# A change to a kernel

A Trainium2 kernel in Tile. Each change is traced through the code before it is run; then its result is given, and at the end why.

## The inputs

From the reference program:

~~~python
D_MODEL = 1024
BATCH = 1
SEQ = 512
DEPTH = 1
MIX_WIDTH = D_MODEL
SSD_WIDTH = MIX_WIDTH // 2
SSD_HEAD_DIM = 64
SSD_HEADS = SSD_WIDTH // SSD_HEAD_DIM
SSD_GROUPS = 2
SSD_STATE = 128
SSD_CONV = 4
SSD_CHUNK = 128
SSD_BC = SSD_GROUPS * SSD_STATE
CONV_CH = SSD_WIDTH + 2 * SSD_BC
S5_WIDTH = MIX_WIDTH - SSD_WIDTH
S5_GROUP_CH = 16
S5_GROUPS = S5_WIDTH // S5_GROUP_CH
S5_STATE = 64
IN_COLS = SSD_WIDTH + CONV_CH + SSD_HEADS + S5_WIDTH
D_FF = ((8 * D_MODEL // 3 + 255) // 256) * 256
N_MOD = 9
ALPHA = (2 * DEPTH) ** 0.25
BETA = (8 * DEPTH) ** -0.25
LN_EPS = 1e-5
kernel_name = 'hymba_ssd_s5_macaron_deepnorm'
~~~

The reference program's inputs, by name, type and shape:

~~~text
x: float32 [1, 512, 1024]
c: float32 [1, 1024]
w_ada: float32 [1, 1024, 9216]
b_ada: float32 [1, 9216]
ffn1_w1: float32 [1, 1024, 2816]
ffn1_w3: float32 [1, 1024, 2816]
ffn1_w2: float32 [1, 2816, 1024]
ln1_g: float32 [1, 1024]
ln1_b: float32 [1, 1024]
w_in: float32 [1, 1024, 2056]
conv_w: float32 [1, 4, 1024]
conv_b: float32 [1, 1024]
dt_bias: float32 [1, 8]
a_log: float32 [1, 8]
d_ssd: float32 [1, 8]
ssd_norm_w: float32 [1, 512]
s5_a_re: float32 [1, 32, 64]
s5_a_im: float32 [1, 32, 64]
s5_log_dt: float32 [1, 32]
s5_b_re: float32 [1, 32, 64, 16]
s5_b_im: float32 [1, 32, 64, 16]
s5_c_re: float32 [1, 32, 16, 64]
s5_c_im: float32 [1, 32, 16, 64]
s5_d: float32 [1, 512]
w_glu: float32 [1, 512, 512]
b_glu: float32 [1, 512]
w_out: float32 [1, 1024, 1024]
ln2_g: float32 [1, 1024]
ln2_b: float32 [1, 1024]
ffn2_w1: float32 [1, 1024, 2816]
ffn2_w3: float32 [1, 1024, 2816]
ffn2_w2: float32 [1, 2816, 1024]
ln3_g: float32 [1, 1024]
ln3_b: float32 [1, 1024]
~~~

## The kernel

This version passes the check below. Parts that the changes do not touch are left out, as marked.

~~~python
import math
from contextlib import ExitStack
import numpy as np
import concourse.bass as bass
import concourse.tile as tile
from concourse import mybir
from concourse.masks import make_identity
F32 = mybir.dt.float32
F32R = mybir.dt.float32r
BF16 = mybir.dt.bfloat16
I32 = mybir.dt.int32
AF = mybir.ActivationFunctionType
ALU = mybir.AluOpType
PSUM = bass.MemoryType.PSUM
ADD, SUB, MUL = ALU.add, ALU.subtract, ALU.mult
P = 128
S = 512
D = 1024
DFF = 2816
NF = DFF // P
KD = D // P
NT = S // P
ALPHA = 2.0 ** 0.25
EPS = 1e-5
NH = 8
NC = 4
COLS = (("ln1_g", 8), ("ln1_b", 8), ("ln2_g", 8), ("ln2_b", 8), ("conv_w", 32), ("conv_b", 8),
        ("ssd_norm_w", 4), ("b_glu", 4))
INS = ['x', 'c', 'w_ada', 'b_ada', 'ffn1_w1', 'ffn1_w3', 'ffn1_w2', 'ln1_g', 'ln1_b',
# ... lines 30 to 33 left out
def bc(ap, *dims):
    for axis, n in dims:
        ap = ap.unsqueeze(axis)
        shape = list(ap.shape)
        shape[axis] = n
        ap = ap.to_broadcast(shape)
    return ap
class Layer:
    def __init__(self, tc, ctx, ins, out):
# ... lines 43 to 46 left out
        pool = lambda name, bufs, **k: ctx.enter_context(tc.tile_pool(name=name, bufs=bufs, **k))
        self.cp = pool("const", 1)
        self.ps = pool("ps", 8, space=PSUM)
        self.raw = pool("raw", 4)
        self.wsp = pool("wsp", 4)
        self.resp = pool("res", 1)
        self.gates = pool("gates", 1)
        self.tmp = pool("tmp", 2)
        self.sm = pool("small", 2)
        self.wq, self.wr, self.wt, self.wi, self.we, self.wd = [], {}, {}, 0, 0, 0
        self.wlimit = 1 << 30
        self.early = 0
        self.later = []
        self.pin = False
    def nm(self, s):
        self.n += 1
        return f"{s}{self.n}"
    def bank(self, shape=None, dt=F32):
        return self.ps.tile(shape or [P, 512], dt, tag="ps", name=self.nm("ps"))
    def tt(self, out, a, b, op):
        self.nc.vector.tensor_tensor(out=out, in0=a, in1=b, op=op)
    def ts(self, out, a, s1, op0, s2=None, op1=None):
        if op1 is None:
            self.nc.vector.tensor_scalar(out=out, in0=a, scalar1=s1, scalar2=None, op0=op0)
        else:
            self.nc.vector.tensor_scalar(out=out, in0=a, scalar1=s1, scalar2=s2, op0=op0, op1=op1)
    def stt(self, out, a, s, b, op0, op1, **k):
        self.nc.vector.scalar_tensor_tensor(out=out, in0=a, scalar=s, in1=b, op0=op0, op1=op1, **k)
    def split(self, src, hi, lo, act=True, pin=False):
        keep = self.tc.keep_in_program_order if pin else lambda i: i
        if act:
            keep(self.nc.scalar.copy(out=hi, in_=src))
        else:
            keep(self.nc.vector.tensor_copy(hi, src))
        self.tt(lo, src, hi.bitcast(F32), SUB)
    def mm3(self, o, lh, ll, rh, rl, first, last):
        mm = self.nc.tensor.matmul
        mm(o, lh, rh, start=first, stop=False)
        mm(o, lh, rl, start=False, stop=False)
        self.last_mm = mm(o, ll, rh, start=False, stop=last)
    def load(self, src, shape, tag="raw", eng=None):
        t = self.raw.tile([P, 1024], F32, tag=tag, name=self.nm("raw"))
        n = int(np.prod(shape[1:]))
        v = t[:, :n]
        if len(shape) == 3:
            v = v.rearrange("p (a b) -> p a b", b=shape[2])
        (eng or self.nc.sync).dma_start(out=v, in_=src)
        return v
    def want(self, srcs, shape, alloc=None, scale=None):
        self.wq.append((srcs if isinstance(srcs, list) else [srcs], shape, alloc, scale))
    def wdma(self, i):
        while self.wd < min(len(self.wq), i):
            srcs, shape = self.wq[self.wd][:2]
            n = int(np.prod(shape[1:]))
            if self.wd < self.early:
                raw = self.accp.tile([P, 512], F32, tag="ew", bufs=8, name=self.nm("ew"))
            else:
                raw = self.raw.tile([P, 1024], F32, tag="raw", name=self.nm("raw"))
# ... lines 105 to 114 left out
    def wahead(self, i):
        self.wdma(i)
        while self.we < min(len(self.wq), self.wlimit, i):
            _, shape, alloc, scale = self.wq[self.we]
            raw = self.wr.pop(self.we)
            n = raw.shape[1]
            if alloc:
                hi, lo = alloc()
            else:
                hi = self.wsp.tile([P, 1024], F32R, tag="whi", name=self.nm("whi"))
                lo = self.wsp.tile([P, 1024], F32R, tag="wlo", name=self.nm("wlo"))
            view = lambda t: t[:, :n].rearrange("p (a b) -> p a b", b=shape[2])
            if scale is not None:
                self.tt(view(raw), view(raw), bc(scale(), (1, shape[1])), MUL)
            self.split(raw, hi[:, :n], lo[:, :n], self.we > 0, self.pin)
            self.wt[self.we] = (view(hi), view(lo))
            self.we += 1
    def wnext(self, ahead=2):
        i = self.wi
        self.wi += 1
        self.wahead(i + ahead + 1)
        self.wdma(i + ahead + 3)
        return self.wt.pop(i)
    def rsqrt(self, out, var, n):
        x = self.sm.tile([P, 16], F32, tag="rs_x", bufs=4, name=self.nm("rsx"))[:, :n]
        self.nc.gpsimd.tensor_scalar(out=x, in0=var, scalar1=EPS, scalar2=None, op0=ADD)
        self.nc.gpsimd.tensor_tensor(out=out, in0=x, in1=self.mhalf[:, :n], op=ALU.pow)
    def setup_consts(self):
        nc, cp, i = self.nc, self.cp, self.i
        self.ident = cp.tile([P, P], F32, name="ident")
        make_identity(nc, self.ident)
        self.ones = cp.tile([P, P], F32, name="ones")
        nc.vector.memset(self.ones, 1.0)
        self.onesr = cp.tile([P, P], F32R, name="onesr")
        nc.vector.tensor_copy(self.onesr, self.ones)
        self.mhalf = cp.tile([P, 2], F32, name="mhalf")
        nc.vector.memset(self.mhalf, -0.5)
        cc = self.tmp.tile([P, 8], F32, tag="t2", name="ccol")
        nc.scalar.dma_start(out=cc, in_=i['cT'])
        b_ada = cp.tile([P, 72], F32, name="b_ada")
        nc.scalar.dma_start(out=b_ada, in_=i['badaT'])
        self.cs = cp.tile([P, 8], F32, name="cs")
        nc.scalar.activation(self.cs, cc, AF.Silu)
        self.cs32 = cp.tile([P, 8, 32], F32, name="cs32")
        nc.scalar.activation(self.cs32, bc(cc, (2, 32)), AF.Silu)
        self.col = {"b_ada": b_ada}
    def setup_cols(self):
        cols = self.cp.tile([P, P], F32, name="cols")
        self.nc.sync.dma_start(out=cols[:, 0:80], in_=self.i['colsT'])
        r = 0
        for nm, n in COLS:
            self.col[nm] = cols[:, r:r + n]
            r += n
    def warm(self, n):
        ps = self.bank()
        for _ in range(n):
            self.nc.tensor.matmul(ps, self.onesr, bc(self.onesr, (1, 4)), start=True, stop=True)
    def ada_cols(self, ps, chunk):
        nc = self.nc
        sb = self.tmp.tile([P, 1024], F32, tag="t4", name=self.nm("modsb"))[:, :512]
        nc.scalar.copy(out=sb, in_=ps)
# ... lines 176 to 180 left out
        mc = self.cp.tile([P, 16], F32, tag=f"modc{chunk}", name=self.nm("modc"))
# ... lines 182 to 186 left out
    def ada_loads(self, src, n):
        ws = []
        g = 4 // n
        for k in range(0, KD, g):
            w = self.accp.tile([P, g, 2, n * P], F32, tag="ra", bufs=8, name=self.nm("ra"))
            self.nc.sync.dma_start(out=w, in_=src[:, k:k + g])
            ws.extend(w[:, a] for a in range(g))
        return ws
    def ada_first(self, k0, n, ws, mc, mid):
        nc = self.nc
        acc = self.accp.tile([P, 2, 2 * P], F32, tag="acc", bufs=1, name=self.nm("acc"))[:, :, :n * P]
# ... lines 198 to 202 left out
        bank = self.bank()
# ... lines 204 to 210 left out
        sb = self.tmp.tile([P, 256], F32, tag="t2", name=self.nm("modsb"))[:r, :]
        nc.scalar.copy(out=sb, in_=bank[:r, 0:256])
# ... lines 213 to 217 left out
        t = self.accp.tile([P, 2, 2], F32, tag="mct", bufs=2, name=self.nm("mct"))[:, :, :n]
        self.tt(t, ptv[:, :, 0], cut(self.b01), ADD)
        self.tt(cut(mc), ptv[:, :, 1], t, ADD)
    def ada_acc(self, chunk, box):
        nc = self.nc
        acc = self.accp.tile([P, D], F32, tag="acc", bufs=1, name=self.nm("acc"))
        for k in range(KD):
            w = self.accp.tile([P, D], F32, tag="ra", bufs=2, name=self.nm("ra"))
# ... lines 226 to 233 left out
            yield
    def ada_pair(self, chunk, res):
        nc = self.nc
        box = []
# ... lines 238 to 251 left out
    def ada_gate(self, chunk, fac, res):
        nc = self.nc
        row = self.gates.tile([P, D], F32, tag="gate", bufs=2, name=self.nm("gate"))
        nc.sync.dma_start(out=row, in_=self.i['b_ada'][0:1, chunk * D:(chunk + 1) * D].to_broadcast([P, D]))
        if fac != 1.0:
            self.ts(row, row, fac, MUL)
        box = []
        yield from self.ada_acc(chunk, box)
        hi, lo = [self.tmp.tile([P, D], F32R, tag="t4", name=self.nm("gs")) for _ in range(2)]
        self.split(box[0], hi, lo)
        yield
        yield
        for j in range(2):
            sl = slice(j * 512, (j + 1) * 512)
            ps = self.bank()
            nc.tensor.matmul(ps, self.onesr, hi[:, sl], start=True, stop=False)
            nc.tensor.matmul(ps, self.onesr, lo[:, sl], start=False, stop=True)
            self.stt(row[:, sl], ps, fac, row[:, sl], MUL, ADD)
        res.append(row)
        yield
    def row_load(self, pool, nm, tag):
        t = pool.tile([P, D], F32, tag=tag, name=self.nm("row"))
        self.nc.sync.dma_start(out=t, in_=self.i[nm][0:1, :].to_broadcast([P, D]))
        return t
    def to_h(self, hT, t, xn, G, B, parts=((0, 4), (4, 4)), act=3):
        nc = self.nc
        tf = self.tmp.tile([P, KD, P], F32, tag="t4", name=self.nm("tf"))
        for k0, n in parts:
# ... lines 280 to 283 left out
            for m in range(n):
                k = k0 + m
                if m < act:
                    nc.scalar.activation(tf[:, k, :], ps[:, m, :], AF.Identity,
                                         scale=G[:, k:k + 1], bias=B[:, k:k + 1])
                else:
                    self.ts(tf[:, k, :], ps[:, m, :], G[:, k:k + 1], MUL, B[:, k:k + 1], ADD)
            if isinstance(hT, list):
                for k in range(k0, k0 + n, 2):
                    o = hT[k // 2][:, t]
                    self.split(tf[:, k:k + 2, :], o[:, :, 0, :], o[:, :, 1, :])
            else:
                ks = slice(k0, k0 + n)
                self.split(tf[:, ks, :], hT[:, t, ks, 0, :], hT[:, t, ks, 1, :])
    def want_up(self, w, early=(), first=0, alloc=None):
        for f in range(NF):
            for j in range(2):
                if (f, j) not in early:
                    self.want(w[f][:, j], [P, KD, P], alloc if f < first else None)
    def want_up_early(self, w, early, parts):
        for k0, n in parts:
            for f in sorted(set(f for f, _ in early)):
                if (f, 1) in early:
                    self.want(w[f][:, :, k0:k0 + n], [P, 2 * n, P])
                else:
                    self.want(w[f][:, 0, k0:k0 + n], [P, n, P])
    def up_early(self, hT, part, early, pss):
        k0, n = part
        for f, j in early:
            if j == 0:
                hi, lo = self.wnext()
            if k0 == 0:
                pss[f, j] = self.bank()
            for k in range(n):
                self.mm3(pss[f, j], hi[:, n * j + k, :], lo[:, n * j + k, :], self.hk(hT, k0 + k, 0),
                         self.hk(hT, k0 + k, 1), k0 == 0 and k == 0, k0 + k == KD - 1)
            yield
    def glue(self, gp, g, f, pa, pb):
        nc = self.nc
        if f % 2 == 0:
            self.gt = gp.tile([P, 2, S], F32, tag="g", bufs=NF // 2, name=self.nm("g"))
        s = self.tmp.tile([P, 512], F32, tag="t2", name=self.nm("sl"))
        nc.scalar.activation(s, pa, AF.Silu)
        self.tt(self.gt[:, f % 2, :], s, pb, MUL)
        g.append(self.gt[:, f % 2, :])
    def hk(self, hT, k, n):
        return hT[k // 2][:, :, k % 2, n, :] if isinstance(hT, list) else hT[:, :, k, n, :]
    def up(self, hT, gp, g, f0, jobs, per, halves=0, late=None, done=None):
        if halves:
            ws = [(self.wnext(), self.wnext()) for _ in range(halves)]
            pss = [(self.bank(), self.bank()) for _ in range(halves)]
            for th in range(2):
                for (w, ps) in zip(ws, pss):
                    for j in range(2):
                        hi, lo = w[j]
                        o = ps[j][:, th * 256:th * 256 + 256]
                        for k in range(KD):
                            self.mm3(o, hi[:, k, :], lo[:, k, :], self.hk(hT, k, 0)[:, 2 * th:2 * th + 2],
                                     self.hk(hT, k, 1)[:, 2 * th:2 * th + 2], k == 0, k == KD - 1)
                        if j == 1:
                            self.flush(max(0, len(self.later) - 1), False)
            for ps in pss:
                self.glue(gp, g, f0, *ps)
                f0 += 1
        for f in range(f0, NF):
            pss = []
            for j in range(2):
                if done is not None and (f, j) == (f0, 0):
                    pss.append(done)
                    continue
                hi, lo = self.wnext()
                ps = self.bank()
                for k in range(KD):
                    self.mm3(ps, hi[:, k, :], lo[:, k, :], self.hk(hT, k, 0), self.hk(hT, k, 1),
                             k == 0, k == KD - 1)
                    if k % 4 == 3:
                        n = 2 * j + k // 4
                        part = lambda m: m * (n + 1) // 4 - m * n // 4
                        if n == 3:
                            self.glue(gp, g, f, pss[0], ps)
                        self.step(jobs, part(per))
                        if late and f >= late[2]:
                            self.step(late[0], part(late[1]))
                pss.append(ps)
    def flush(self, keep=0, after=True):
        with self.tc.high_priority(), ExitStack() as ctx:
            if after:
                ctx.enter_context(self.tc.issue_after(self.last_mm.ins))
            while len(self.later) > keep:
                self.later.pop(0)()
    def step(self, jobs, n):
        for _ in range(n):
            while jobs:
                try:
                    next(jobs[0])
                    break
                except StopIteration:
                    jobs.pop(0)
    def want_down(self, nk, w, gate=None, tail=0, alloc=None):
        for hf in range(2):
            sl = slice(hf * 512, hf * 512 + 512)
            for f0 in range(0, nk, 2):
                late = hf == 1 and f0 >= nk - 2 * tail
                self.want(w[f0 * P:(f0 + 2) * P, sl].rearrange("(a p) n -> p a n", p=P), [P, 2, 512],
                          alloc if late else None,
                          (lambda sl=sl: gate()[:, sl]) if gate and hf == 1 else None)
    def down(self, nk, getl, drain, tail, jobs=None, per=1):
        for hf in range(2):
            pss = [self.bank() for _ in range(NT)]
            held = []
            for f0 in range(0, nk, 2):
                wh, wl = self.wnext()
                for a in range(2):
                    f = f0 + a
                    lh, ll = getl(f)
                    if hf == 1 and f >= nk - tail:
                        held.append((f, lh, ll, wh[:, a, :], wl[:, a, :]))
                        continue
                    for t in range(NT):
                        sl = slice(t * P, (t + 1) * P)
                        self.mm3(pss[t], lh[:, sl], ll[:, sl], wh[:, a, :], wl[:, a, :],
                                 f == 0, f == nk - 1)
                    self.step(jobs, per)
            for t in range(NT):
                sl = slice(t * P, (t + 1) * P)
                for f, lh, ll, h, l in held:
                    self.mm3(pss[t], lh[:, sl], ll[:, sl], h, l, f == 0, f == nk - 1)
                self.flush(1)
                with self.tc.high_priority():
                    drain(t, hf, pss[t])
    def make_drain(self, res, gate, after, rows=None):
        stats = {}
        def drain(t, hf, ps):
            sl = slice(hf * 512, hf * 512 + 512)
            y = res[t][:, sl]
            if rows and hf == 1:
                self.stt(y, y, ALPHA, ps, MUL, ADD)
            else:
                tm = self.tmp.tile([P, 512], F32, tag="t2", name=self.nm("dr"))
                self.tt(tm, ps, gate()[:, sl], MUL)
                self.stt(y, y, ALPHA, tm, MUL, ADD)
            if hf == 0:
                stats[t] = self.sm.tile([P, 2, 6], F32, tag="st", bufs=4, name=self.nm("st"))
            self.nc.vector.bn_stats(stats[t][:, hf, :], y)
            if hf == 1:
                mv = self.sm.tile([P, 2], F32, tag="mv", bufs=4, name=self.nm("mv"))
                self.nc.vector.bn_aggr(mv, stats[t])
                rs = self.sm.tile([P, 1], F32, tag="rs", bufs=4, name=self.nm("rs"))
                self.rsqrt(rs, mv[:, 1:2], 1)
                if rows is None:
                    self.ts(res[t], res[t], mv[:, 0:1], SUB, rs, MUL)
                    self.later.append(lambda: after(t))
                else:
                    self.stt(res[t], res[t], mv[:, 0:1], rows[0], SUB, MUL)
                    for h in range(2):
                        sl = slice(h * 512, h * 512 + 512)
                        self.stt(res[t][:, sl], res[t][:, sl], rs, rows[1][:, sl], MUL, ADD)
                        after(t, sl)
        return drain
    def vexp(self, out, x, shape):
        mk = lambda n: self.pre.tile(shape, F32, tag="ve" + n, name=self.nm("ve"))
# ... lines 445 to 457 left out
        for last in (False, True):
# ... lines 459 to 464 left out
            ri = self.pre.tile(shape, I32, tag="vei", name=self.nm("vei"))
            self.nc.vector.tensor_copy(ri, r)
            self.tt(out if last else p, p, ri.bitcast(F32), MUL)
    def vsincos(self, sn, cs, th, shape):
        mk = lambda n: self.pre.tile(shape, F32, tag="vs" + n, name=self.nm("vs"))
# ... lines 470 to 473 left out
        left = math.pi / 2
# ... lines 475 to 512 left out
        self.tt(sn, r, q, ADD)
    def cmul(self, orr, oi, ar, ai, br, bi, t1, t2, conj=False):
        for o, x, y, op in ((orr, br, bi, ADD if conj else SUB), (oi, bi, br, SUB if conj else ADD)):
            t = o if t1 is None else t1
            self.tt(t, ar, x, MUL)
            self.tt(t2, ai, y, MUL)
            self.tt(o, t, t2, op)
    def s5_setup(self, pre):
# ... lines 521 to 523 left out
        pt = lambda n, shape=sh: pre.tile(shape, F32, tag=n, name=n)
        bt = {}
        for nm in ('s5_b_re', 's5_b_im'):
# ... lines 527 to 535 left out
        for nm in ('s5_c_re', 's5_c_im'):
# ... lines 537 to 540 left out
        t1, t2, t3 = pt("s5t1"), pt("s5t2"), pt("s5t3")
# ... lines 542 to 549 left out
        A = [None] + [(pt(f"a{k}r"), pt(f"a{k}i")) for k in (1, 2, 3, 4)]
# ... lines 551 to 560 left out
        self.cmul(fr, fi, ar, ai, nr, A[1][1], t1, t2, conj=True)
# ... lines 562 to 580 left out
        E = (pt("Er", [P, 4, P]), pt("Ei", [P, 4, P]))
# ... lines 582 to 584 left out
        u1, u2 = pt("s5u1", w3), pt("s5u2", w3)
        mpart = lambda: pre.tile([P, 4, P], F32, tag="s5mp", bufs=2, name=self.nm("s5mp"))
        for b in range(4):
# ... lines 588 to 610 left out
            for n in range(2):
# ... lines 612 to 614 left out
                M = mpart()
# ... lines 616 to 618 left out
            for n in range(2):
                M = mpart()
# ... lines 621 to 630 left out
            x1, x2 = [pre.tile([P, 4, 64], F32, tag="s5x", bufs=2, name=self.nm("s5x")) for _ in range(2)]
# ... lines 632 to 653 left out
            M = mpart()
# ... lines 655 to 664 left out
    def s5_load(self, sp, b, part):
        k0, n = ((0, 4), (4, 3))[part]
        M = sp.tile([P, n, 4, P], F32, tag=f"s5M{part}", bufs=2, name=self.nm("s5M"))
        self.nc.sync.dma_start(out=M, in_=self.s5_dram[b][:, k0:k0 + n])
        return M
    def s5_u(self, U, ups):
        nc = self.nc
        uv = ups.rearrange("p (t i) -> p i t", i=4)
        for r in range(4):
            for ii in range(4):
                o, a = U[32 * ii:32 * ii + 32, r, :], uv[32 * r:32 * r + 32, ii, :]
                if (r + ii) % 4 < 3:
                    nc.scalar.copy(out=o, in_=a)
                else:
                    nc.vector.tensor_copy(o, a)
    def s5_scan(self, sp, b, M, U):
# ... lines 681 to 687 left out
        mk = lambda n: sp.tile([P, 4, P], F32, tag="s5" + n, bufs=1, name=self.nm("s5" + n))
        d0, vr, vi = mk("d0"), mk("vr"), mk("vi")
        t = self.tmp.tile([P, 512], F32, tag="t2", name=self.nm("s5t")).rearrange("p (r t) -> p r t", r=4)
        nc.scalar.copy(out=d0, in_=bc(self.s5_m4[:, 4 * b:4 * b + 4], (2, P)))
# ... lines 692 to 697 left out
        X = [sp.tile([P, 4, P], F32, tag=f"s5X{n}", bufs=1, name=self.nm("s5X")) for n in range(2)]
# ... lines 699 to 704 left out
    def s5_y(self, M, U, X, G):
        nc = self.nc
        ps = self.bank()
        pv = ps.rearrange("p (t j) -> p j t", j=4)
        for j in range(4):
            for n, rhs in enumerate((U, X[0], X[1])):
                for r in range(4):
                    nc.tensor.matmul(pv[32 * r:32 * r + 32, j, :], M[:, n, r, 32 * j:32 * j + 32],
                                     rhs[:, r, :], start=(n == 0), stop=(n == 2))
        return nc.scalar.copy(out=G, in_=ps).ins
    def s5_glu(self, G, mixT, after):
        nc = self.nc
        gl = []
        def split(k):
            gl.append(self.tmp.tile([P, 2, S], F32R, tag="t4", name=self.nm("ghl")))
            self.split(G[k], gl[k][:, 0, :], gl[k][:, 1, :])
# ... lines 721 to 736 left out
        for o in range(4):
            s = self.tmp.tile([P, 512], F32, tag="t2", name=self.nm("sg"))
# ... lines 739 to 741 left out
    def ssd_dt(self, hT, dp):
        nc, i = self.nc, self.i
        w = dp.tile([P, KD, 8], F32, name="wdt")
        nc.sync.dma_start(out=w, in_=i['w_in'][0][:, 1536:1544].rearrange("(k p) h -> p k h", p=P))
        wr = dp.tile([P, KD, 16], F32R, name="wdtr")
# ... lines 747 to 752 left out
        fm = self.tmp.tile([16, 512], F32, tag="t2", name="dtfm")
        nc.scalar.copy(out=fm, in_=ps[0:16, :])
# ... lines 755 to 758 left out
        mk = lambda n: dp.tile(sh, F32, name=n)
        par = dp.tile([P, 3, NH], F32, name="ssdpar")
        for n, nm in enumerate(('dt_bias', 'a_log', 'd_ssd')):
# ... lines 762 to 766 left out
        an = dp.tile([P, NH], F32, name="ssda")
# ... lines 768 to 797 left out
        self.csel = dp.tile([P, NC, P], F32R, name="csel")
        t = self.tmp.tile([NC * NH, NC, P], F32, tag="t2", name="cselt")
# ... lines 800 to 807 left out
        bd = self.tmp.tile([NC * NH, NH, P], F32, tag="t4", name="bd")
        self.tt(bd, bc(pt, (1, NH)), bc(self.hsel, (2, P)), MUL)
        self.acr = dp.tile([P, 4, P], F32R, name="acr")
# ... lines 811 to 814 left out
    def ssd_consts(self):
        nc = self.nc
        self.tri = self.cp.tile([P, P], F32, name="tri")
# ... lines 818 to 820 left out
        self.identb = self.cp.tile([P, P], BF16, name="identb")
        nc.vector.tensor_copy(self.identb, self.ident)
        self.hsel = self.cp.tile([NC * NH, NH], F32, name="hsel")
# ... lines 824 to 827 left out
        self.mask = self.cp.tile([P, P], BF16, name="mask")
        self.ts(self.mask, self.tri, 1.0, SUB, 2.0 ** 127, MUL)
    def conv_block(self, b, ps, out):
        nc = self.nc
        cw, cb = self.col["conv_w"], self.col["conv_b"]
        acc = self.tmp.tile([P, 512], F32, tag="t2", name=self.nm("cv"))
        nc.scalar.activation(acc, ps, AF.Identity, scale=cw[:, 24 + b:25 + b], bias=cb[:, b:b + 1])
        for s in (1, 2, 3):
            k = (3 - s) * 8 + b
            self.stt(acc[:, s:], ps[:, :S - s], cw[:, k:k + 1], acc[:, s:], MUL, ADD)
        return nc.scalar.activation(out, acc, AF.Silu).ins
    def ssd_scores(self, q, c, B, C):
# ... lines 840 to 845 left out
        bt = q.tile([P, 2, P], F32, tag="bt", bufs=4, name=self.nm("bt"))
        cbt = q.tile([P, 2, P], F32, tag="cbt", bufs=1, name=self.nm("cbt"))
        nc.scalar.copy(out=cbt, in_=ps[:, 0:2, :])
        nc.scalar.copy(out=bt, in_=ps[:, 2:4, :])
        E = q.tile([P, 8, P], F32, tag="E", bufs=4, name=self.nm("E"))
# ... lines 851 to 860 left out
    def ssd_x(self, q, c, xs):
        nc = self.nc
        mk = lambda shape, n, bufs: q.tile(shape, F32, tag=n, bufs=bufs, name=self.nm(n))
# ... lines 864 to 879 left out
    def ssd_state(self, q, c, bt, xe, Hs):
# ... lines 881 to 886 left out
        H = self.sx[:, 2 + c % 2]
# ... lines 888 to 913 left out
    def ssd_norm(self, c, zs):
        nc = self.nc
        ss = self.sm.tile([P, 2], F32, tag="ss", name=self.nm("ss"))
        jk = self.tmp.tile([P, 512], F32, tag="t2", name=self.nm("jk"))
        for g in range(2):
            sl = slice(g * 256, (g + 1) * 256)
            nc.scalar.activation(jk[:, sl], zs[c][:, sl], AF.Square, scale=1.0 / 16, accum_out=ss[:, g:g + 1])
        rs = self.sm.tile([P, 2], F32, tag="ssr", name=self.nm("ssr"))
        self.rsqrt(rs, ss, 2)
        for g in range(2):
            sl = slice(g * 256, (g + 1) * 256)
            self.ts(zs[c][:, sl], zs[c][:, sl], rs[:, g:g + 1], MUL)
    def ssd_out(self, c, zs, mt):
        nc = self.nc
        ps = self.bank()
        for b in range(4):
            nc.tensor.transpose(ps[:, b * P:(b + 1) * P], zs[c][:, b * P:(b + 1) * P], self.ident)
        tl = slice(c * P, (c + 1) * P)
        tf = self.tmp.tile([P, 512], F32, tag="t2", name=self.nm("ty"))
        for b in range(4):
            bl = slice(b * P, (b + 1) * P)
            nc.scalar.mul(out=tf[:, bl], in_=ps[:, bl], mul=self.col["ssd_norm_w"][:, b:b + 1])
        tf3 = tf.rearrange("p (b t) -> p b t", b=4)
        self.split(tf3, mt[:, 0:4, 0, tl], mt[:, 0:4, 1, tl])
    def zw_alloc(self):
        t = self.mp.tile([P, 2, 1024], F32R, tag="zx", bufs=4, name=self.nm("zw"))
        return t[:, 0], t[:, 1]
    def want_mixer(self):
        w_in = self.i['w_in'][0]
        for k in range(0, KD, 2):
            self.want(w_in[k * P:(k + 2) * P, 0:512].rearrange("(a p) n -> p a n", p=P), [P, 2, 512],
                      self.zw_alloc)
        cols = [1544 + b * P for b in range(4)] + [512 + b * P for b in (4, 6, 5, 7, 0, 1, 2, 3)]
        for c0 in cols:
            self.want(w_in[:, c0:c0 + P].rearrange("(k p) f -> p k f", p=P), [P, KD, P])
        for k in (0, 2):
            self.want(self.i['w_glu'][0][k * P:(k + 2) * P, :].rearrange("(a p) n -> p a n", p=P), [P, 2, 512])
        for hf in range(2):
            for k in (4, 6, 0, 2):
                self.want(self.i['w_out'][0][k * P:(k + 2) * P, hf * 512:hf * 512 + 512].rearrange(
                    "(a p) n -> p a n", p=P), [P, 2, 512])
    def mixer(self, hT, hp, job, finish):
        nc, tc, i = self.nc, self.tc, self.i
        with ExitStack() as ctx:
            mp = ctx.enter_context(tc.tile_pool(name="mix", bufs=1, reuse_waits="tile"))
# ... lines 959 to 961 left out
            zs = [mp.tile([P, S], F32, tag=f"zs{k}", name=f"zs{k}") for k in range(4)]
            dt = self.ssd_dt(hT, mp)
            with tc.tile_pool(name="aff", bufs=1, reuse_waits="tile") as ap:
# ... lines 965 to 976 left out
            big = [mp.tile([P, 4, S], F32, tag="zx", bufs=4, name=f"zx{k}") for k in range(4)]
            G, xT, U = [big[0][:, k] for k in range(4)], [big[1 + k // 4][:, k % 4] for k in range(8)], []
            Ub = [big[3][:, k].rearrange("p (r t) -> p r t", r=4) for k in range(4)]
            def proj():
                wh, wl = self.wnext()
                ps = self.bank()
                for k in range(KD):
                    self.mm3(ps, wh[:, k, :], wl[:, k, :], hT[:, :, k, 0, :], hT[:, :, k, 1, :],
                             k == 0, k == KD - 1)
                return ps
            def conv(b):
                return self.conv_block(b, proj(), xT[b])
            with tc.tile_pool(name="s5", bufs=1, reuse_waits="tile") as sp:
                M, X = ([], []), []
                def load(part):
                    if len(M[part]) < 4:
                        M[part].append(self.s5_load(sp, len(M[part]), part))
                def u():
                    U.append(Ub[len(U)])
                    self.s5_u(U[-1], proj())
                def scan():
                    b = len(X)
                    X.append(self.s5_scan(sp, b, M[0][b], U[b]))
                    load(0)
                def y(b):
                    i = self.s5_y(M[1][b], U[b], X[b], G[b])
                    load(1)
                    return i
# ... lines 1005 to 1028 left out
            mt = hp.tile([P, 8, 2, S], F32R, tag="hT", name="mixT")
            mixT.extend(mt[:, k] for k in range(8))
            self.sx = mp.tile([P, 4, S], F32, tag="zx", bufs=4, name="sx")
            with tc.tile_pool(name="ssd", bufs=1, reuse_waits="tile") as q:
                sc, xx = [], []
                def scores():
                    sc.append(self.ssd_scores(q, len(sc), xT[4:6], xT[6:8]))
                def tr():
                    xx.append(self.ssd_x(q, len(xx), xT[0:4]))
# ... lines 1038 to 1043 left out
                H = [None]
                st = lambda c: H.append(self.ssd_state(q, c, sc[c][1], xx[c][1], H[c]))
                def yy(c):
                    self.ssd_y(q, c, xT[6:8], sc[c][0], xx[c][0], xx[c][2], zs, H[c])
                    self.ssd_norm(c, zs)
# ... lines 1049 to 1067 left out
        return out
    def out_proj(self, mixT, finish):
        order = (4, 5, 6, 7, 0, 1, 2, 3)
        sl = [slice(t * P, (t + 1) * P) for t in range(NT)]
        for hf in range(2):
# ... lines 1073 to 1094 left out
PARTS = ((0, 1), (1, 2), (3, 2), (5, 2), (7, 1))
# ... lines 1096 to 1106 left out
    rows = lambda n: inputs[n].reshape(-1, P).T
# ... lines 1108 to 1115 left out
def body(tc, ins, out):
    nc = tc.nc
    EARLY = [(0, 0), (0, 1), (1, 0), (1, 1), (2, 0), (2, 1), (3, 0)]
    tile_pool = lambda name, **k: tc.tile_pool(name=name, bufs=1, reuse_waits="tile", **k)
    with ExitStack() as ctx:
        edge = ctx.enter_context(tile_pool("edge", side="right"))
        edge.tile([P, 56], F32, name="edge")
        L = Layer(tc, ctx, ins, out)
        L.setup_consts()
        L.ssd_consts()
        L.want_up_early(ins['up1'], EARLY, PARTS)
        L.early = len(L.wq)
        L.want_up(ins['up1'], EARLY)
        TAIL = 4
        HALVES = 2
        def g_alloc():
            return [L.fp.tile([P, 1024], F32R, tag="g", bufs=NF // 2, name=L.nm("wg")) for _ in range(2)]
        def h_alloc():
            t = L.fp.tile([P, 2, 1024], F32R, tag="hx", bufs=4, name=L.nm("wx"))
            return t[:, 0], t[:, 1]
        g1, g2, g3, m2, m3 = [], [], [], [], []
        L.want_down(NF, ins['ffn1_w2'][0])
        L.wlimit = len(L.wq)
        L.want_mixer()
        L.want_up(ins['up2'], (), HALVES, g_alloc)
        L.want_down(NF, ins['ffn2_w2'][0], lambda: g3[0], TAIL, h_alloc)
        hctx, gctx, pctx, fctx, xctx = [ExitStack() for _ in range(5)]
        hp = hctx.enter_context(tile_pool("hp", side="right"))
        hT = hp.tile([P, NT, KD, 2, P], F32R, tag="hT", name="hT1")
        m1 = L.cp.tile([P, 16], F32, name="m1")
        g, pss, res = [], {}, []
        for t in range(NT):
            res.append(L.resp.tile([P, D], F32, tag=f"res{t}", name=f"res{t}"))
        def xres():
            for t in range(NT):
                nc.sync.dma_start(out=res[t], in_=ins['x'][0, t * P:(t + 1) * P, :])
                yield
        with tile_pool("ada0") as L.accp:
            L.b01 = L.accp.tile([P, 16], F32, name="b01")
            def loads(p):
                k0, n = PARTS[p]
                ws = L.ada_loads(ins[f'ada{p}'], n)
                xt = L.accp.tile([P, 2, S], F32, tag="xt", bufs=3, name=L.nm("xt"))[:, :n]
                nc.sync.dma_start(out=xt, in_=ins['xT'][k0 * P:(k0 + n) * P, :].rearrange("(k p) t -> p k t", p=P))
                return ws, xt
            def h(part, xt):
                k0, n = part
                v = lambda a: a.rearrange("p (t q) -> p t q", q=P)
                for m in range(n):
                    k = k0 + m
                    hi, lo = hT[:, :, k, 0, :], hT[:, :, k, 1, :]
                    sc, sh = m1[:, 8 + k:9 + k], m1[:, k:k + 1]
                    nc.scalar.activation(hi, v(xt[:, m]), AF.Identity, scale=sc, bias=sh)
                    tf = L.tmp.tile([P, S], F32, tag="t2", name=L.nm("tf"))
                    L.ts(tf, xt[:, m], sc, MUL, sh, ADD)
                    L.tt(lo, v(tf), hi.bitcast(F32), SUB)
# ... lines 1172 to 1177 left out
            ada = L.ada_first(*PARTS[0], data[0][0], m1, 4)
            next(ada)
            L.pin = True
            L.wahead(1)
            tc.keep_in_program_order(nc.vector.tensor_copy(L.b01[:, 0:8], L.col["b_ada"][:, 0:8]))
            L.ts(L.b01[:, 8:16], L.col["b_ada"][:, 8:16], 1.0, ADD)
            next(ada, None)
            h(PARTS[0], data[0][1])
            for p, part in enumerate(PARTS):
                if p + 2 < len(PARTS):
                    data[p + 2] = loads(p + 2)
                    L.wdma((p + 3) * tiles)
                between = {}
                if p + 1 < len(PARTS):
                    nxt = PARTS[p + 1]
                    ws, xt = data[p + 1]
# ... lines 1194 to 1198 left out
        L.pin = False
        L.setup_cols()
        L.s5_m4 = L.cp.tile([P, 16], F32, name="s5m4")
        L.s5_dram = [tc.dram_tile([P, 7, 4, P], F32, name=f"s5d{b}") for b in range(4)]
        gp = gctx.enter_context(tile_pool("g1"))
        L.accp = gp
        pre = pctx.enter_context(tile_pool("pre"))
        f0 = EARLY[-1][0]
        for f in range(f0):
            L.glue(gp, g, f, pss[f, 0], pss[f, 1])
        jobs = [L.s5_setup(pre)]
        ada = [xres(), L.ada_gate(2, 0.5, g1), L.ada_pair(3, m2), L.ada_pair(6, m3), L.ada_gate(5, 1.0, g2)]
        L.up(hT, gp, g, f0, jobs, 4, late=(ada, 3, 11), done=pss[f0, 0])
        L.step(jobs, 1000)
        pctx.close()
        def ln_cols(lg, lb, m):
            G = L.sm.tile([P, 8], F32, tag="G", name=L.nm("G"))
            B = L.sm.tile([P, 8], F32, tag="B", name=L.nm("B"))
            L.tt(G, L.col[lg], m[1], MUL)
            L.tt(B, L.col[lb], m[1], MUL)
            L.tt(B, B, m[0], ADD)
            return G, B
        def getl_of(g, pool, bufs=7):
            def getl(f):
                t = pool.tile([P, 2, S], F32R, tag="ghl", bufs=bufs, name=L.nm("ghl"))
                L.split(g[f], t[:, 0, :], t[:, 1, :])
                return t[:, 0, :], t[:, 1, :]
            return getl
        def affine(pool, lg, lb):
            for nm, op in ((lg, MUL), (lb, ADD)):
                row = L.row_load(pool, nm, "lnr")
                for t in range(NT):
                    yield
                    L.tt(res[t], res[t], row, op)
        gl = gctx.enter_context(tile_pool("ghl1"))
        hT2 = hp.tile([P, NT, KD, 2, P], F32R, tag="hT", name="hT2")
        GB = []
        def ln1(t):
            if not GB:
                GB.extend(ln_cols('ln1_g', 'ln1_b', m2))
            L.to_h(hT2, t, res[t], *GB)
# ... lines 1240 to 1242 left out
        hT3, GB2 = [], []
        def ln2(t):
            if not GB2:
                GB2.extend(ln_cols('ln2_g', 'ln2_b', m3))
            L.to_h(hT3[0], t, res[t], *GB2)
        rest = L.mixer(hT2, hp, lambda pool: affine(pool, 'ln1_g', 'ln1_b'),
                       L.make_drain(res, lambda: g2[0], ln2))
        fp = fctx.enter_context(tile_pool("f2"))
        L.fp = fp
        hx = [fp.tile([P, NT, 2, 2, P], F32R, tag="hx", bufs=4, name=f"hx{k}") for k in range(4)]
        hT3.append(hx)
        for _ in rest:
            pass
        hctx.close()
        L.accp = xctx.enter_context(tile_pool("x2", side="right"))
        jobs = [L.ada_gate(8, 0.5, g3), affine(L.accp, 'ln2_g', 'ln2_b')]
        g = []
        L.up(hT3[0], fp, g, 0, jobs, 1, halves=HALVES)
        L.step(jobs, 1000)
        xctx.close()
        lng = L.row_load(fp, 'ln3_g', "lng")
        lnb = L.row_load(fp, 'ln3_b', "lnb")
        def last(t, sl):
            nc.sync.dma_start(out=out[0, t * P:(t + 1) * P, sl], in_=res[t][:, sl])
        with tile_pool("ghl2", side="right") as gl:
            L.down(NF, getl_of(g, gl, 2 * TAIL), L.make_drain(res, lambda: g3[0], last, (lng, lnb)), 2 * TAIL)
        fctx.close()
def kernel(**inputs):
    import concourse.bacc as bacc
    from concourse.bass_utils import run_bass_kernel_spmd
    nc = bacc.Bacc("TRN2", target_bir_lowering=False, num_devices=1)
    arrays, ins = {}, {}
    for name, a in layouts({n: np.asarray(inputs[n]) for n in INS}).items():
        a = np.ascontiguousarray(a)
        arrays[f"in_{name}_dram"] = a
        ins[name] = nc.dram_tensor(f"in_{name}_dram", a.shape, mybir.dt.from_np(a.dtype),
                                   kind="ExternalInput").ap()
    out = nc.dram_tensor("out_0_dram", (1, S, D), F32, kind="ExternalOutput").ap()
    with tile.TileContext(nc) as tc:
        body(tc, ins, out)
    r = run_bass_kernel_spmd(nc, [arrays], core_ids=[0])
    return r.results[0]["out_0_dram"]
~~~

## The check

Each version is built for the chip and then run in the instruction-level simulator with its race detector on. The run must end, and the outputs must be finite and agree with the reference within bounds. A version can fail by a data race, a semaphore race, a deadlock, NaN or inf, wrong values, a read of memory that it has not written, or a refusal by the build. The simulator fills memory that was never written with NaN and refuses most reads of bytes that still belong to an earlier tile. Tile gives a tile its slot at its first write; tiles of one tag take their slots in the order in which the code first writes them, while other ready work may be reordered; a deadlock over slots is found when the kernel is built. The race detector takes semaphore waits and drains, with what follows from them, as order. Queue order serves between TensorE's matmuls and transposes, except in the row-tile case below; on another engine it does not order a compute instruction's write after an earlier compute instruction's read, whatever the distance. It also counts as data races, when nothing orders them, two engines on one PSUM bank and 32-partition quadrant, reads included; two matmuls from different row tiles of one tiling mode into one bank and quadrant; and two Pool instructions in which different Q7 cores both read or both write the same 16 partitions, the cores being counted from each operand's start partition. A wait on an engine's compute instruction covers its earlier compute instructions. Most reads of SBUF or PSUM bytes last written under another tensor's name are refused, padding included.

## Change 1, to the kernel above

~~~diff
--- before.py
+++ after.py
@@ -79,11 +79,11 @@
         else:
             keep(self.nc.vector.tensor_copy(hi, src))
         self.tt(lo, src, hi.bitcast(F32), SUB)
-    def mm3(self, o, lh, ll, rh, rl, first, last):
+    def mm3(self, o, lh, ll, rh, rl, first, last, **k):
         mm = self.nc.tensor.matmul
-        mm(o, lh, rh, start=first, stop=False)
-        mm(o, lh, rl, start=False, stop=False)
-        self.last_mm = mm(o, ll, rh, start=False, stop=last)
+        mm(o, lh, rh, start=first, stop=False, **k)
+        mm(o, lh, rl, start=False, stop=False, **k)
+        self.last_mm = mm(o, ll, rh, start=False, stop=last, **k)
     def load(self, src, shape, tag="raw", eng=None):
         t = self.raw.tile([P, 1024], F32, tag=tag, name=self.nm("raw"))
         n = int(np.prod(shape[1:]))
@@ -290,13 +290,13 @@
                     self.ts(tf[:, k, :], ps[:, m, :], G[:, k:k + 1], MUL, B[:, k:k + 1], ADD)
             if isinstance(hT, list):
                 for k in range(k0, k0 + n, 2):
-                    o = hT[k // 2][:, t]
+                    o = hT[k // 4][:, t, k % 4:k % 4 + 2]
                     self.split(tf[:, k:k + 2, :], o[:, :, 0, :], o[:, :, 1, :])
             else:
                 ks = slice(k0, k0 + n)
                 self.split(tf[:, ks, :], hT[:, t, ks, 0, :], hT[:, t, ks, 1, :])
-    def want_up(self, w, early=(), first=0, alloc=None):
-        for f in range(NF):
+    def want_up(self, w, early=(), first=0, alloc=None, nf=NF):
+        for f in range(nf):
             for j in range(2):
                 if (f, j) not in early:
                     self.want(w[f][:, j], [P, KD, P], alloc if f < first else None)
@@ -327,8 +327,8 @@
         self.tt(self.gt[:, f % 2, :], s, pb, MUL)
         g.append(self.gt[:, f % 2, :])
     def hk(self, hT, k, n):
-        return hT[k // 2][:, :, k % 2, n, :] if isinstance(hT, list) else hT[:, :, k, n, :]
-    def up(self, hT, gp, g, f0, jobs, per, halves=0, late=None, done=None):
+        return hT[k // 4][:, :, k % 4, n, :] if isinstance(hT, list) else hT[:, :, k, n, :]
+    def up(self, hT, gp, g, f0, jobs, per, halves=0, late=None, done=None, nf=NF):
         if halves:
             ws = [(self.wnext(), self.wnext()) for _ in range(halves)]
             pss = [(self.bank(), self.bank()) for _ in range(halves)]
@@ -345,7 +345,7 @@
             for ps in pss:
                 self.glue(gp, g, f0, *ps)
                 f0 += 1
-        for f in range(f0, NF):
+        for f in range(f0, nf):
             pss = []
             for j in range(2):
                 if done is not None and (f, j) == (f0, 0):
@@ -365,6 +365,146 @@
                         if late and f >= late[2]:
                             self.step(late[0], part(late[1]))
                 pss.append(ps)
+    def h_sums(self, hq, new, gp, gts):
+        nc = self.nc
+        v = lambda k, t: hq[k][:, 2 * t:2 * t + 2]
+        hi, lo = lambda a: a[:, :, :, 0, :], lambda a: a[:, :, :, 1, :]
+        for _ in range(3):
+            gts.append(gp.tile([P, 2, S], F32, tag="g", bufs=NF // 2, name=self.nm("g")))
+        x, y, z = [t.rearrange("p a (b q) -> p (a b) q", q=P).rearrange("p (t k) q -> p t k q", t=2)
+                   for t in gts]
+        def join(o, a):
+            self.tt(o, hi(a).bitcast(F32), lo(a).bitcast(F32), ADD)
+        def split(x, o):
+            nc.scalar.copy(out=hi(o), in_=x)
+            self.tt(lo(o), x, hi(o).bitcast(F32), SUB)
+        join(x, v(1, 1))
+        yield
+        join(y, v(0, 1))
+        yield
+        self.tt(x, x, y, SUB)
+        split(x, new[0])
+        yield
+        join(z, v(0, 0))
+        yield
+        self.stt(x, x, -1.0, z, MUL, SUB)
+        split(x, new[1])
+        yield
+        self.tt(z, z, y, SUB)
+        split(z, new[2])
+        yield
+        join(y, v(1, 0))
+        yield
+        self.stt(y, y, -1.0, x, MUL, SUB)
+        self.s4 = lambda: split(y, v(0, 1))
+    def up_fast(self, hq, new, gp, gts, g, w, f0, last, jobs):
+        nc = self.nc
+        units = [(f, j) for f in range(f0, NF, 2) for j in range(2)]
+        v = lambda k, t: hq[k][:, 2 * t:2 * t + 2]
+        raws, ops, hold = {}, {}, {}
+        def load(u):
+            f, j = units[u]
+            ts = []
+            for kh in range(2):
+                t = self.raw.tile([P, 1024], F32, tag="raw", name=self.nm("raw"))
+                for m in range(2):
+                    nc.sync.dma_start(out=t[:, 512 * m:512 * m + 512].rearrange("p (k n) -> p k n", k=4),
+                                      in_=w[f + m][:, j, 4 * kh:4 * kh + 4])
+                ts.append(t)
+            raws[u] = ts
+        def split(u, raw, names):
+            n = 512 * len(names)
+            hi = self.wsp.tile([P, 1024], F32R, tag="whi", name=self.nm("whi"))
+            lo = self.wsp.tile([P, 1024], F32R, tag="wlo", name=self.nm("wlo"))
+            self.split(raw[:, :n], hi[:, :n], lo[:, :n])
+            for m, name in enumerate(names):
+                x = lambda t: t[:, 512 * m:512 * m + 512].rearrange("p (k n) -> p k n", k=4)
+                ops[u, name] = (x(hi), x(lo))
+        lo_, hi_ = slice(0, 512), slice(512, 1024)
+        c = self.gates.tile([P, 1024], F32, tag="gate", bufs=2, name="wsum")
+        def prep_a(u):
+            a, b = raws[u]
+            self.tt(c[:, lo_], a[:, hi_], b[:, hi_], ADD)
+            self.tt(a[:, hi_], a[:, hi_], a[:, lo_], ADD)
+            split(u, a, ("b11", "t1"))
+            self.tt(c[:, hi_], a[:, hi_], b[:, hi_], ADD)
+        def prep_b(u):
+            split(u, raws[u][1], ("b21", "b22"))
+        def prep_c(u):
+            split(u, c, ("t3", "t2"))
+            b = raws[u][1]
+            self.tt(b[:, lo_], b[:, lo_], c[:, hi_], ADD)
+        def prep_d(u):
+            split(u, raws[u][1], ("t4",))
+        def prod(u, bank, name, x, first):
+            wh, wl = ops.pop((u, name))
+            for k in range(4):
+                self.mm3(bank[:, 0:256], wh[:, k, :], wl[:, k, :], x[:, :, k, 0, :], x[:, :, k, 1, :],
+                         first and k == 0, k == 3, skip_group_check=not first)
+        def finish(u):
+            f, j = units[u]
+            bank, cp, gt = hold.pop(u)
+            prod(u, bank, "t4", v(1, 1), False)
+            if j == 0:
+                nc.scalar.activation(gt[:, 0, 256:512], bank[:, 0:256], AF.Silu)
+            else:
+                self.tt(gt[:, 0, 256:512], gt[:, 0, 256:512], bank[:, 0:256], MUL)
+        load(0)
+        yield
+        load(1)
+        yield
+        prep_a(0)
+        yield
+        prep_b(0)
+        yield
+        self.s4()
+        gt = None
+        for u, (f, j) in enumerate(units):
+            if j == 0:
+                gt = gts.pop() if gts else gp.tile([P, 2, S], F32, tag="g", bufs=NF // 2, name=self.nm("g"))
+                g.extend((gt[:, 0, :], gt[:, 1, :]))
+            cp = self.tmp.tile([P, 4, 256], F32, tag="t4", name=self.nm("cp"))
+            p1, u2, p5 = [cp[:, n] for n in range(3)]
+            A = self.bank()
+            prod(u, A, "b11", v(0, 0), True)
+            nc.scalar.copy(out=p1, in_=A[:, 0:256])
+            prep_c(u)
+            C = self.bank()
+            prod(u, C, "t1", new[0], True)
+            nc.scalar.copy(out=p5, in_=C[:, 0:256])
+            if u > 0:
+                finish(u - 1)
+            if u + 1 < len(units):
+                prep_a(u + 1)
+            else:
+                last()
+            prep_d(u)
+            if u + 2 < len(units):
+                load(u + 2)
+            prod(u, A, "t2", new[1], False)
+            nc.scalar.copy(out=u2, in_=A[:, 0:256])
+            self.step(jobs, 1)
+            B = self.bank()
+            prod(u, B, "b21", v(1, 0), True)
+            self.tt(p1, p1, B[:, 0:256], ADD)
+            if j == 0:
+                nc.scalar.activation(gt[:, 0, 0:256], p1, AF.Silu)
+            else:
+                self.tt(gt[:, 0, 0:256], gt[:, 0, 0:256], p1, MUL)
+            prod(u, C, "b22", v(0, 1), False)
+            self.stt(u2, u2, -1.0, C[:, 0:256], MUL, SUB)
+            if u + 1 < len(units):
+                prep_b(u + 1)
+            prod(u, A, "t3", new[2], False)
+            self.stt(p5, p5, -1.0, A[:, 0:256], MUL, SUB)
+            s = cp[:, 1:3].rearrange("p a b -> p (a b)")
+            if j == 0:
+                nc.scalar.activation(gt[:, 1, :], s, AF.Silu)
+            else:
+                self.tt(gt[:, 1, :], gt[:, 1, :], s, MUL)
+            hold[u] = (A, cp, gt)
+        yield
+        finish(len(units) - 1)
     def flush(self, keep=0, after=True):
         with self.tc.high_priority(), ExitStack() as ctx:
             if after:
@@ -416,7 +556,7 @@
         def drain(t, hf, ps):
             sl = slice(hf * 512, hf * 512 + 512)
             y = res[t][:, sl]
-            if rows and hf == 1:
+            if rows is not None and hf == 1:
                 self.stt(y, y, ALPHA, ps, MUL, ADD)
             else:
                 tm = self.tmp.tile([P, 512], F32, tag="t2", name=self.nm("dr"))
@@ -1128,17 +1268,20 @@
         L.want_up(ins['up1'], EARLY)
         TAIL = 4
         HALVES = 2
+        FAST = 6
         def g_alloc():
             return [L.fp.tile([P, 1024], F32R, tag="g", bufs=NF // 2, name=L.nm("wg")) for _ in range(2)]
+        wx = []
         def h_alloc():
-            t = L.fp.tile([P, 2, 1024], F32R, tag="hx", bufs=4, name=L.nm("wx"))
-            return t[:, 0], t[:, 1]
+            if not wx:
+                t = L.fp.tile([P, 4, 1024], F32R, tag="hx", bufs=2, name=L.nm("wx"))
+                wx.extend([(t[:, 0], t[:, 1]), (t[:, 2], t[:, 3])])
+            return wx.pop(0)
         g1, g2, g3, m2, m3 = [], [], [], [], []
         L.want_down(NF, ins['ffn1_w2'][0])
         L.wlimit = len(L.wq)
         L.want_mixer()
-        L.want_up(ins['up2'], (), HALVES, g_alloc)
-        L.want_down(NF, ins['ffn2_w2'][0], lambda: g3[0], TAIL, h_alloc)
+        L.want_up(ins['up2'], (), HALVES, g_alloc, FAST)
         hctx, gctx, pctx, fctx, xctx = [ExitStack() for _ in range(5)]
         hp = hctx.enter_context(tile_pool("hp", side="right"))
         hT = hp.tile([P, NT, KD, 2, P], F32R, tag="hT", name="hT1")
@@ -1180,7 +1323,8 @@
             L.pin = True
             L.wahead(1)
             tc.keep_in_program_order(nc.vector.tensor_copy(L.b01[:, 0:8], L.col["b_ada"][:, 0:8]))
-            L.ts(L.b01[:, 8:16], L.col["b_ada"][:, 8:16], 1.0, ADD)
+            tc.keep_in_program_order(nc.vector.tensor_scalar(
+                out=L.b01[:, 8:16], in0=L.col["b_ada"][:, 8:16], scalar1=1.0, scalar2=None, op0=ADD))
             next(ada, None)
             h(PARTS[0], data[0][1])
             for p, part in enumerate(PARTS):
@@ -1249,23 +1393,47 @@
                        L.make_drain(res, lambda: g2[0], ln2))
         fp = fctx.enter_context(tile_pool("f2"))
         L.fp = fp
-        hx = [fp.tile([P, NT, 2, 2, P], F32R, tag="hx", bufs=4, name=f"hx{k}") for k in range(4)]
+        hx = [fp.tile([P, NT, 4, 2, P], F32R, tag="hx", bufs=2, name=f"hx{k}") for k in range(2)]
         hT3.append(hx)
         for _ in rest:
             pass
         hctx.close()
         L.accp = xctx.enter_context(tile_pool("x2", side="right"))
-        jobs = [L.ada_gate(8, 0.5, g3), affine(L.accp, 'ln2_g', 'ln2_b')]
+        sctx = ExitStack()
+        sp = sctx.enter_context(tile_pool("f3"))
+        hs = [sp.tile([P, 2, 4, 2, P], F32R, tag="hs", bufs=3, name=f"hs{k}") for k in range(3)]
         g = []
-        L.up(hT3[0], fp, g, 0, jobs, 1, halves=HALVES)
+        def down2():
+            L.want_down(NF, ins['ffn2_w2'][0], lambda: g3[0], TAIL, h_alloc)
+            L.wahead(L.wi + 2)
+        gts = []
+        jobs = [L.h_sums(hx, hs, fp, gts), L.ada_gate(8, 0.5, g3)]
+        fast = L.up_fast(hx, hs, fp, gts, g, ins['up2'], FAST, down2, jobs)
+        lead = [(next(fast) for _ in range(4))]
+        L.up(hT3[0], fp, g, 0, jobs, 4, halves=HALVES, late=(lead, 4, FAST - 1), nf=FAST)
+        L.step(lead, 4)
+        next(fast)
         L.step(jobs, 1000)
         xctx.close()
-        lng = L.row_load(fp, 'ln3_g', "lng")
-        lnb = L.row_load(fp, 'ln3_b', "lnb")
+        sctx.close()
+        rp = fctx.enter_context(tile_pool("rows"))
+        ln3 = []
+        def row(nm):
+            t = rp.tile([P, D], F32, tag="row", bufs=2, name=L.nm("row"))
+            nc.sync.dma_start(out=t, in_=ins[nm][0:1, :].to_broadcast([P, D]))
+            return t
+        def affine2():
+            for r, op in ((row('ln2_g'), MUL), (row('ln2_b'), ADD)):
+                for t in range(NT):
+                    yield
+                    L.tt(res[t], res[t], r, op)
+            ln3.extend((row('ln3_g'), row('ln3_b')))
+        jobs = [fast, affine2()]
         def last(t, sl):
             nc.sync.dma_start(out=out[0, t * P:(t + 1) * P, sl], in_=res[t][:, sl])
         with tile_pool("ghl2", side="right") as gl:
-            L.down(NF, getl_of(g, gl, 2 * TAIL), L.make_drain(res, lambda: g3[0], last, (lng, lnb)), 2 * TAIL)
+            L.down(NF, getl_of(g, gl, 2 * TAIL), L.make_drain(res, lambda: g3[0], last, ln3), 2 * TAIL,
+                   jobs)
         fctx.close()
 def kernel(**inputs):
     import concourse.bacc as bacc
~~~

### Trace

1. Hunks in order.
 - `mm3`: forwards `**k` to the three matmuls.
 - `to_h`, `hk`: list layout becomes four k per tile.
 - `want_up`, `up`: gain `nf`.
 - `h_sums`: three "g" tiles as scratch; writes `new[0..2]`; defers `s4`.
 - `up_fast`: tags raw, whi/wlo, gate ("wsum"), t4 ("cp"), g, ps.
 - `make_drain`: tests `rows is not None`.
 - `h_alloc`, `hx`: tag "hx", two slots of four blocks.
 - `b01`: second write is pinned.
 - Body: pools "f3" and "rows", `down2`, `affine2`, jobs passed to `down`.

2. Layout. `hx` is [P,4,4,2,128] F32R, 4·4·2·128·4 = 16384 B; the `h_alloc` tile [P,4,1024] is also 16384 B. `to_h` at k=0,2,4,6 writes tile k//4, positions k%4 and k%4+1, and `hk` reads the same places. TAIL 4 gives f0 = 14,16,18,20, four pairs from two tiles. Sizes and indices agree.

3. Is the seven-product algebra right? Let Akt be `v(k,t)` renamed by token row: A11=v(0,0), A12=v(1,0), A21=v(0,1), A22=v(1,1).
 `h_sums`: new0 = A22−A21; new1 = −(A22−A21)−A11; new2 = A11−A21; y = −A12−new1 = A11+A22−A21−A12.
 Weights: t1=b11+b12, t3=b12+b22, t2=b11+b12+b22, t4=t2+b21.
 Bank A holds A11·b11, and p1+B = A11b11+A12b21.
 −u2−C = −A11b11+(A11+A22−A21)t2−(A22−A21)t1−y·b22 = A11b12+A12b22.
 −p5−A after t3 leaves A21b12+A22b22.
 A after t4 leaves A21b11+A22b21.
 The destinations `gt[:,0,0:256]`, `gt[:,1,0:256]`, `gt[:,1,256:512]` and `gt[:,0,256:512]` match these four.

4. Weight order. `prep_a` forms b12+b22 before overwriting b12 with t1, then t2 from t1+b22. `prep_b` splits b21, b22 before `prep_c` overwrites b21. `prep_a(u+1)` rewrites `c` after `prep_c(u)` has read both halves. Raws: loads 0 and 1 take four slots, and `load(2)` stands after `prep_d(0)`, the last reader of unit 0. Each tile is filled by two 512-column DMAs.

5. Is A21 overwritten too early? `up` with per=4 over f=2..5 makes 16 job steps. `h_sums` has seven yields; step 8 ends it, sets `s4` and enters `ada_gate`. `lead` runs exactly four `next(fast)` at f=5: load, load, `prep_a`, `prep_b`. `self.s4()` runs in the later bare `next(fast)`, after the last `hk` read. Closed.

6. PSUM. In bank A, `first and k == 0` sets start once; t2, t3 and t4 have start=False. The Trainium skill's PSUM page says a matmul without first_mm adds where the bit is set, and engine reads leave bits alone. No other start goes into A or C meanwhile, and only the written columns 0:256 are read. ACT and DVE readers of a bank are separated by PE writes, and Tile orders same-bank pairs. Each vector op takes one PSUM tensor. `p1`, `u2` and `p5` are copied first, so this holds.

7. Can tag "t4" (two slots) deadlock? `ada_acc` is partly left out; its printed yield sits in an eight-trip loop. Steps 8..15 take k=0..7, and step 16 splits hi and lo, filling both slots. Their matmuls come two resumptions later, in unit 1, yet `cp(0)` is first written in unit 0. `p1`'s copy must therefore wait for matmuls later in the code.
 Do those matmuls need anything blocked? Bank first writes run A0, C0, B0, A1, C1, ada0, ada1: seven of eight slots. A0, C0 and B0 need unit 0 splits, and A1 and C1 need split b11/t1 of unit 1. The wsp order is b11t1(0), b21b22(0), t3t2(0), b11t1(1): four slots, none waiting on `cp`. `c` for unit 1 waits only on `prep_c(0)`. So the gate matmuls can become ready, hi/lo are released, and `cp(0)` follows. This needs reordering of ready work, which the check allows.

8. Other slots. Tag "gate": g1 and g2 are finished; g3 is first written at step 8 and "wsum" at f=5, taking two slots. Tag "g": eight weight tiles are freed after the halves; final live tiles are 3 + 3 reused + 5 = 11. z is popped first, after its last reader; y is popped at unit 2, after `s4`.
 At the end the wsp order is b11t1(15), t4(14), b21b22(15), t3t2(15), d0, d1, t4(15). d0 and d1 take the first two once consumed, and t4(15) takes the slot of b21b22, whose products do not depend on t4(15). The last unit has no cycle.

9. Queue bookkeeping. `down2` appends the down weights after the twelve up items are consumed, and hf=0 items carry no scale. `g3` is appended in unit 1, before any scale call. Where `wlimit` is lifted is not printed, so it decides nothing here.

10. Final stage. The first `step` after f=0 runs `finish(15)`, which writes `gt[:,0,256:512]` of f=20 and reads `hx[1]`, not the closed "f3" pool. `getl(20)` comes later. The generator then ends and `affine2` starts. It needs nine resumptions of 22, so all res updates precede the drain of hf=0. `ln3` is filled by then, before `rows[0]` is indexed at hf=1. The `is not None` test sees the originally empty list properly.

11. Space. f2 loses two 4 KiB rows: 76 KiB. With f3 at 24 and x2 at 12 (without lnr; its printed tags) the sum is 112 KiB. The earlier tail was 84+32=116, and the new tail is 76+8+32=116. The peak does not grow.

12. Remaining. The `b01` write keeps its operands and gains only a pin. `h_sums` views are [P,2,4,128] on both sides. `g` grows by two per pair, f=6..20, reaching 22.

13. Weighing. No certain fault was met. The riskiest access is the first write of `cp(0)` while gate hi/lo hold both t4 slots; the count of seven banks and four ready wsp slots closes it. The unseen lift of `wlimit` and the scheduler's handling of that inversion remain. The forecast is a pass.

Verdict before the run: it passes the check (chance of passing: 71 in 100).

### Result

The version passed the check. It also gave the right result on a Trainium2 chip.

## Why change 1 passed

A near version was refused by the build:

~~~text
ValueError: Not enough space for pool "ghl2" with 32 kb per partition, max_allocated=0 in MemoryType.SB. There was 18 kb per partition left
  Pool allocated at kernel.py:1423
  line 1439, in kernel: body(tc, ins, out)
  line 1251, in body: with ExitStack() as ctx:
~~~

From that version to this one (the hunks that bear on the fault; 7 others are left out):

~~~diff
--- before.py
+++ after.py
@@ -1393,5 +1400,6 @@
         hctx.close()
         L.accp = xctx.enter_context(tile_pool("x2", side="right"))
-        sp = fctx.enter_context(tile_pool("f3"))
+        sctx = ExitStack()
+        sp = sctx.enter_context(tile_pool("f3"))
         hs = [sp.tile([P, 2, 4, 2, P], F32R, tag="hs", bufs=3, name=f"hs{k}") for k in range(3)]
         g = []
@@ -1407,20 +1416,22 @@
         L.step(jobs, 1000)
         xctx.close()
-        rows = [sp.tile([P, 2, D], F32, tag="hs", bufs=3, name=f"lnr{k}") for k in range(2)]
-        def row(k, n, nm):
-            nc.sync.dma_start(out=rows[k][:, n], in_=ins[nm][0:1, :].to_broadcast([P, D]))
-            return rows[k][:, n]
+        sctx.close()
+        rp = fctx.enter_context(tile_pool("rows"))
+        ln3 = []
+        def row(nm):
+            t = rp.tile([P, D], F32, tag="row", bufs=2, name=L.nm("row"))
+            nc.sync.dma_start(out=t, in_=ins[nm][0:1, :].to_broadcast([P, D]))
+            return t
         def affine2():
-            for n, (nm, op) in enumerate((('ln2_g', MUL), ('ln2_b', ADD))):
-                r = row(0, n, nm)
+            for r, op in ((row('ln2_g'), MUL), (row('ln2_b'), ADD)):
                 for t in range(NT):
                     yield
                     L.tt(res[t], res[t], r, op)
+            ln3.extend((row('ln3_g'), row('ln3_b')))
         jobs = [fast, affine2()]
-        lng, lnb = row(1, 0, 'ln3_g'), row(1, 1, 'ln3_b')
         def last(t, sl):
             nc.sync.dma_start(out=out[0, t * P:(t + 1) * P, sl], in_=res[t][:, sl])
         with tile_pool("ghl2", side="right") as gl:
-            L.down(NF, getl_of(g, gl, 2 * TAIL), L.make_drain(res, lambda: g3[0], last, (lng, lnb)), 2 * TAIL,
+            L.down(NF, getl_of(g, gl, 2 * TAIL), L.make_drain(res, lambda: g3[0], last, ln3), 2 * TAIL,
                    jobs)
         fctx.close()
~~~

The place that the message names is SBUF when "ghl2" opens. It needs 8 slots of `[P, 2, S]` F32R, 4 KiB each: the 32 kb of the message.

The near version entered "f3" on `fctx`, so its three 8 KiB "hs" slots stayed allocated until after `L.down`, reused for the norm rows. With "f2" at 44 + 32 = 76 KiB, those two pools held 100 KiB, and 18 kb were left.

Here "f3" is entered on `sctx`. `sctx.close()` returns 24 KiB before `rp = fctx.enter_context(tile_pool("rows"))` takes 8 KiB. The two pools that persist then hold 84 KiB, so about 18 + 16 = 34 KiB are left and "ghl2" fits with roughly 2 KiB over.

The close is sound because the only product left for `down`, "t4" in `finish(15)`, reads `v(1, 1)` from `hx[1]`, which is in "f2". No product reads `hs` after the close.

The deciding rule, that a pool must fit beside those still open, comes from the message. The seven hunks left out are not printed, and the refused build says nothing of them, since it stopped at the pool.

The trace in hindsight. Step 11 decided the space question: its tail of 76 + 8 + 32 = 116 KiB, without "f3", recounts correctly and equals the old 84 + 32. It compares peaks without forming the free space; the message now implies about 2 KiB of margin. Step 10 supplies why "f3" may close.

The product algebra, the 16 job steps, seven yields, seven banks and nine of 22 resumptions all recount.

The result settles the open doubts of step 13: the inversion on tag "t4" gave no deadlock, and the unprinted lift of `wlimit` did no harm. Step 7 leaned on partly left-out `ada_acc` and on reordering by the scheduler; step 9 left `wlimit` open.

To carry over. When a change adds a scratch pool before a phase that opens a large one, check which ExitStack owns it, add up the pools still open at the large pool, and confirm that no deferred work reads the closed one.
